# A change to a kernel

A Trainium2 kernel in raw Bass. Each change is traced through the code before it is run; then its result is given, and at the end why.

## The inputs

From the reference program:

~~~python
D_MODEL = 1024
BATCH = 1
SEQ = 256
DEPTH = 2
N_MIXERS = 4
D_FF = 2816
EPS = 1e-6
S5_GROUP = 16
S5_GROUPS = D_MODEL // S5_GROUP
S5_STATE = 64
DT_MIN = 1e-3
DT_MAX = 1e-1
CONV_W = 31
GM_CHUNK = 128
GM_E = 2 * D_MODEL
GM_HEADS = 8
HEAD_DIM = 64
AT_HEADS = D_MODEL // HEAD_DIM
PATTERNS = ((128, 1), (512, 4), (2048, 16))
N_PATTERNS = len(PATTERNS)
BLOCK = 128
NUM_BUCKETS = 32
MAX_DISTANCE = 2048
N_A_LAYERS = DEPTH // 2
N_B_LAYERS = DEPTH - N_A_LAYERS
ALPHA = (2.0 * DEPTH) ** 0.25
BETA = (8.0 * DEPTH) ** -0.25
LN_EPS = 1e-5
NEG_INF = -1e30
RET_HEADS = 4
RET_QK_DIM = D_MODEL // RET_HEADS
RET_V_DIM = 2 * D_MODEL // RET_HEADS
RET_CHUNK = 128
RET_IN = 2 * RET_HEADS * RET_QK_DIM + 2 * RET_HEADS * RET_V_DIM
NSA_HEADS = 16
NSA_GROUPS = 4
NSA_REP = NSA_HEADS // NSA_GROUPS
NSA_HEAD_DIM = D_MODEL // NSA_HEADS
N_BRANCH = 3
CMP_STRIDE = 16
CMP_LEN = 2 * CMP_STRIDE
CMP_HIDDEN = 256
SLC_BLOCK = 64
SLC_TOPK = 16
WINDOW = 512
Q_BLOCK = 128
PEER_HEADS = 8
def setup_inputs(seed=0):
    out = dict(first_inputs(seed))
    for name, value in second_inputs(seed + 1).items():
        if name != "x":
            out[name + "_2"] = value
    return out
def setup_inputs(seed=0):
    import zlib
    import numpy as np
    out = dict(_drawn_inputs(seed))
    spreads = {}
    factors = {'s5_a_re': 200.0,
     's5_b_glu': 8.0,
     'cv_b_in': 6.198,
     'cv_dw_b': 3.854,
     'cv_ln_b': 6.541,
     'cv_b_out': 4.499,
     'ada_b_2': 3.247,
     'kv_ada_b_2': 29.218,
     'cmp_pe_2': 8.0,
     'cmp_b1_2': 64.0,
     's5_a_im': 15.884,
     's5_log_dt': 15.933,
     's5_b_re': 23.762,
     's5_b_im': 24.406,
     's5_c_re': 23.658,
     's5_c_im': 24.693}
    for name, (base, spread) in spreads.items():
        noise = np.random.default_rng([zlib.crc32(name.encode()), seed]).standard_normal(out[name].shape)
        drawn = base * np.exp(spread * noise) if base else spread * noise
        out[name] = jnp.asarray(drawn.astype(out[name].dtype))
    for name, factor in factors.items():
        out[name] = (out[name] * factor).astype(out[name].dtype)
    return out
~~~

## The kernel

This version passes the check below. Parts that the changes do not touch are left out, as marked.

~~~python
from contextlib import ExitStack, contextmanager, nullcontext
import numpy as np
import concourse.bass as bass
from concourse import mybir
ALU = mybir.AluOpType
ACT = mybir.ActivationFunctionType
AX = mybir.AxisListType
F32 = mybir.dt.float32
F32R = mybir.dt.float32r
U32 = mybir.dt.uint32
I32 = mybir.dt.int32
P = 128
D = 1024
KC = D // P
# ... lines 15 to 17 left out
TILE = 1024
RING = 4
HALVES = 4
HALF = TILE // 2
# ... lines 22 to 26 left out
RH, RDK, RDV = 4, 256, 512
# ... lines 28 to 31 left out
PH, PK, PTOP = 8, 128, 16
ON_VECTOR, ON_GPSIMD, ON_SCALAR = (0, 1), (2,), (3,)
HELD = 40
EXTRA = 17
KEPT = HELD + EXTRA
# ... lines 37 to 43 stand in the diff
HELD_EXP = 28
STATE, GH = 64, 16
# ... lines 46 to 49 left out
MOD_ROWS = 16
# ... lines 51 to 66 left out
class Ring:
    def __init__(self, k, total):
        self.k, self.total = k, total
        self.landed = [k.nc.alloc_semaphore(f"landed{j}") for j in range(RING)]
        self.hi_done = k.nc.alloc_semaphore("hi_done")
        self.lo_done = k.nc.alloc_semaphore("lo_done")
        self.used = k.nc.alloc_semaphore("used")
# ... lines 74 to 76 left out
        first = self.next
        self.next += n
        return first
    def part(self, n, half, lo):
        return self.k.parts[:, (2 * n + half) % HALVES, lo, :]
    def raw(self, n, half):
        return self.k.ring[:, n % RING, half * HALF:(half + 1) * HALF]
    def wait_split(self, pe, n, half, i=0):
        pe.wait_ge(self.lo_done, 2 * n + half + 1 + 2 * RING * i)
    def wait_used(self, eng, n, more=0):
        eng.wait_ge(self.used, 2 * n + 2 + 2 * more)
    def split_hi(self, act, n, i=0, halves=(0, 1)):
        act.wait_ge(self.landed[n % RING], 16 * (n // RING + 1) + 16 * i)
        for half in halves:
            if not known(i) or n >= 2:
                act.wait_ge(self.used, 2 * n + half - HALVES + 1 + 2 * RING * i)
            act.activation(self.part(n, half, 0), self.raw(n, half), ACT.Copy).then_inc(self.hi_done, 1)
    def split_lo(self, v, n, i=0, halves=(0, 1)):
        for half in halves:
            v.wait_ge(self.hi_done, 2 * n + half + 1 + 2 * RING * i)
            v.tensor_tensor(self.part(n, half, 1), self.raw(n, half), self.part(n, half, 0).bitcast(F32),
                            ALU.subtract).then_inc(self.lo_done, 1)
    def lo_parts(self, eng, first, begin, end):
        if begin:
            eng.wait_ge(self.lo_done, 2 * (first + begin))
# ... lines 102 to 104 left out
    def stream(self, sp, early=(), late=()):
# ... lines 106 to 110 left out
        def load(n, i=0):
            if not known(i) or n >= RING:
                sp.wait_ge(self.lo_done, 2 * (n - RING) + 2 + 2 * RING * i)
            sp.dma_start(self.k.ring[:, n % RING, :], self.k.dram["wts"][n + i * RING]).then_inc(self.landed[n % RING], 16)
# ... lines 115 to 135 left out
def stage(k, names):
# ... lines 137 to 142 left out
        def _(pool):
            pool.drain()
    numbers = sorted(x.num for x in sems.values())
    begin = 0
    for at in range(1, len(numbers) + 1):
# ... lines 148 to 174 left out
        first = full * unroll
    else:
        first = unroll
# ... lines 178 to 180 left out
    at = COLS[name]
    return k.cols[:, at + i:at + i + 1] if known(i) else k.cols[:, bass.ds(i + at, 1)]
def bc(ap, shape):
    return ap.broadcast_to(shape)
# ... lines 185 to 187 left out
        def _(sp):
            k.w.stream(sp)
        @block.tensor
        def _(pe):
            for c2 in range(KC // 2):
                for c in (2 * c2, 2 * c2 + 1):
                    for tt in range(TT):
                        at = (c % 2) * T + tt * P
                        last = pe.transpose(k.ps[:, 4 + c2, at:at + P], src[:, tt, c * P:(c + 1) * P], k.ident[:, :])
                last.then_inc(s["turned"], 1)
        two = lambda ap: ap.rearrange("p (c t) -> p c t", c=2)
        @block.scalar
        def _(act):
            for c2 in range(KC // 2):
                act.wait_ge(s["turned"], c2 + 1)
                act.activation(k.hT[:, 0, 2 * c2:2 * c2 + 2, :], two(k.ps[:, 4 + c2, :]), ACT.Copy).then_inc(s["hi"], 1)
        @block.vector
        def _(v):
            for c2 in range(KC // 2):
                v.wait_ge(s["hi"], c2 + 1)
                v.tensor_tensor(k.hT[:, 1, 2 * c2:2 * c2 + 2, :], two(k.ps[:, 4 + c2, :]),
                                k.hT[:, 0, 2 * c2:2 * c2 + 2, :].bitcast(F32), ALU.subtract)
# ... lines 210 to 213 left out
        def _(sp):
            k.w.stream(sp)
        @block.scalar
        def _(act):
            for h in range(2):
                c = slice(h * n // 2, (h + 1) * n // 2)
                act.activation(dst[0][:, c], src[:, c], ACT.Copy).then_inc(s["hi"], 1)
        @block.vector
        def _(v):
            for h in range(2):
                c = slice(h * n // 2, (h + 1) * n // 2)
                v.wait_ge(s["hi"], h + 1)
                v.tensor_tensor(dst[1][:, c], src[:, c], dst[0][:, c].bitcast(F32), ALU.subtract)
def part(k, lo, n, m):
    return k.hT[:, lo, :, :].rearrange("p c t -> p (c t)")[:, 0:n * m].rearrange("p (c t) -> p c t", c=n)
def products(pe, out, a, b, start, stop):
    for x, y in ((0, 0), (0, 1), (1, 0)):
        last = pe.matmul(out, a(x), b(y), start=start and x + y == 0, stop=stop and x == 1)
    return last
class LastNorm:
    def __init__(self, k, gate, ln_g, ln_b, out):
        self.k, self.gate, self.ln_g, self.ln_b, self.out = k, gate, ln_g, ln_b, out
    def leave(self, s, block, last):
        k, gate, ln_g, ln_b, out = self.k, self.gate, self.ln_g, self.ln_b, self.out
        leaving = Leaving(k, s, last)
# ... lines 239 to 244 left out
        def _(sp):
            sp.dma_start(k.row[:, 0, :], k.dram["rows"][ROWS[ln_g]]).then_inc(s["g_in"], 16)
            sp.dma_start(k.row[:, 1, :], k.dram["rows"][ROWS[ln_b]]).then_inc(s["b_in"], 16)
            for n, (tt, cols) in enumerate(pieces):
                sp.wait_ge(s["l_normed"], n + 1)
                sp.dma_start(rows[:, tt, cols], k.x[:, tt, cols]).then_inc(s["out_done"], 16)
            sp.wait_ge(s["out_done"], 16 * len(pieces))
        @block.scalar
        def _(act):
            for tt in range(TT):
                act.wait_ge(s["l_moments"], tt + 1)
                act.activation(root(tt), aggr(tt)[:, 1:2], ACT.Sqrt, bias=k.eps[:, 2:3]).then_inc(s["l_rooted"], 1)
        @block.vector
        def _(v):
# ... lines 259 to 280 left out
            def finish(tt, cols):
                v.scalar_tensor_tensor(k.x[:, tt, cols], k.tmp[:, tt, cols], inverse(tt), k.row[:, 1, cols],
                                       ALU.mult, ALU.add).then_inc(s["l_normed"], 1)
# ... lines 284 to 298 left out
LEAVE_SEMS = (" rows_in l_biased l_squared l_bias l_gained l_rooted l_updated l_xsquared l_xbias l_xrooted l_normed"
              " l_moments l_inverse l_dve g_in b_in out_done")
class Leaving:
    def __init__(self, k, s, last):
        self.k, self.s, self.last = k, s, last
    def ready(self, eng, tt, half):
        if tt == 0:
            eng.wait_ge(self.s["rows_in"], half + 1)
        else:
            eng.wait_ge(self.k.w.used, 2 * self.last + half + 1)
    def warm(self, pe, n):
        k = self.k
        for j in range(n):
            pe.matmul(k.ps[:, 6, :], k.gatedT[:, 0, 0, 0:P], k.gatedT[:, 0, :, :].rearrange("p a n -> p (a n)"),
                      start=True, stop=True)
class PostNorm:
    def __init__(self, k, s, leaving, coef, biased=False):
        self.k, self.s, self.leaving, self.coef, self.biased = k, s, leaving, coef, biased
    def at(self, n):
        return self.k.stat[:, n:n + 1]
# ... lines 319 to 359 left out
class Entry:
# ... lines 361 to 365 left out
    def turned(self, kc):
        return self.k.ps[:, self.bank[kc], (kc % 2) * T:(kc % 2) * T + T]
    def leave(self, s, block, last):
        k = self.k
        self.left = True
        leaving = Leaving(k, s, last)
        norm = PostNorm(k, s, leaving, self.coef, self.bias)
        at = norm.at
# ... lines 374 to 379 stand in the diff
                           accum_out=at(10)).then_inc(s["l_xsquared"], 1)
            act.wait_ge(s["l_xsquared"], 1)
# ... lines 382 to 390 left out
        def _(v):
# ... lines 392 to 395 left out
            norm.gains(v, 1)
# ... lines 397 to 412 stand in the diff
        @block.scalar
        def _(act):
            for n in range(done, 2):
                k.w.split_hi(act, first + n)
            for kc in range(KC):
                act.wait_ge(s["e_turned"], self.banks(kc))
                act.activation(k.hT[:, 0, kc, :], self.turned(kc), ACT.Copy, scale=col(k, "norm_pre", pre * KC + kc)).then_inc(s["e_hi"], 1)
        @block.vector
        def _(v):
            st = Steps(v, s["e_dve"])
# ... lines 423 to 434 stand in the diff
                if self.of_bank(kc) == kc + 1:
                    last.then_inc(s["e_turned"], 1)
# ... lines 437 to 440 left out
    def enter(self, s, block, first, done):
# ... lines 442 to 451 left out
        turned = lambda kc: k.ps[:, bank[kc], (kc % 2) * T:(kc % 2) * T + T]
# ... lines 453 to 455 left out
        def _(act):
# ... lines 457 to 476 left out
            for kc in range(KC):
                act.wait_ge(s["e_turned"], banks(kc))
                act.activation(k.hT[:, 0, kc, :], turned(kc), ACT.Copy, scale=col(k, "norm_pre", pre * KC + kc)).then_inc(s["e_hi"], 1)
        @block.vector
        def _(v):
# ... lines 482 to 509 left out
            for tt in range(TT):
                v.wait_ge(s["e_rooted"], rooted + tt + 1)
                st.link(v.reciprocal(inv_x(tt), root_x(tt)))
                v.tensor_scalar(k.tmp[:, tt, :], k.x[:, tt, :], inv_x(tt), None, ALU.mult).then_inc(s["e_normed"], 1)
            for kc in range(KC):
                v.wait_ge(s["e_hi"], of_bank(kc))
                v.scalar_tensor_tensor(k.hT[:, 1, kc, :], turned(kc), col(k, "norm_pre", pre * KC + kc),
                                       k.hT[:, 0, kc, :].bitcast(F32), ALU.mult, ALU.subtract).then_inc(s["e_lo"], 1)
        @block.tensor
        def _(pe):
            warm(k, pe, first, WARM if post else 0)
            for tt in range(TT):
                pe.wait_ge(s["e_normed"], tt + 1)
                for kc in range(KC):
                    last = pe.transpose(turned(kc)[:, tt * P:(tt + 1) * P], k.tmp[:, tt, kc * P:(kc + 1) * P], k.ident[:, :])
                    if tt == TT - 1 and of_bank(kc) == kc + 1:
                        last.then_inc(s["e_turned"], 1)
def ln_row(k, n):
    return k.big[:, 28672 + 1024 * n:29696 + 1024 * n]
def ln_loads(k, gate, which=None):
    loads = [(ln_row(k, 0), bc(k.mod_rows[gate:gate + 1, :], [P, D]))]
    if which:
        loads += [(ln_row(k, 1), k.dram["rows"][ROWS["ln_g" + which]]), (ln_row(k, 2), k.dram["rows"][ROWS["ln_b" + which]])]
    return loads
class ModEntry:
    sems = "e_gained e_squared e_rooted e_updated e_inverse e_normed e_turned e_value e_odd e_hi e_lo e_dve e_rows"
    def __init__(self, k, norm, ln=True, coef=1.0, more=None):
        self.k, self.norm, self.ln, self.coef, self.more = k, norm, ln, coef, more
        self.left = False
    def leave(self, s, block, last):
        k = self.k
        self.left = True
        leaving = Leaving(k, s, last)
        norm = PostNorm(k, s, leaving, self.coef)
        half = norm.half
        root, inv, off = (lambda tt, at=at: k.stat[:, at + tt:at + tt + 1] for at in (4, 8, 10))
        aggr = lambda tt: k.stat[:, 12 + 2 * tt:14 + 2 * tt]
        stats = lambda tt: k.stat[:, 16 + 12 * tt:28 + 12 * tt]
        @block.scalar
# ... lines 549 to 554 stand in the diff
                act.wait_ge(s["l_moments"], tt + 1)
                act.activation(root(tt), aggr(tt)[:, 1:2], ACT.Sqrt, bias=k.eps[:, 2:3]).then_inc(s["l_rooted"], 1)
# ... lines 557 to 562 stand in the diff
            v.wait_ge(k.w.early, k.w.n_early)
            if not self.ln:
                for tt in range(TT):
                    norm.gains(v, tt)
                    norm.update(v, st, tt, WHOLE)
                return
            def gated(tt):
                for h in range(2):
                    leaving.ready(v, tt, h)
                    st.done(v.tensor_tensor(half(k.tmp[:, tt, :], h), k.ps[:, 2 * tt + h, :], half(ln_row(k, 0), h), ALU.mult))
            def moments(tt):
                st.wait()
                st.link(v.scalar_tensor_tensor(k.x[:, tt, :], k.x[:, tt, :], ALPHA, k.tmp[:, tt, :], ALU.mult, ALU.add))
# ... lines 576 to 588 left out
        def _(pe):
            leaving.warm(pe, LEAVE_WARM)
            if self.ln:
# ... lines 592 to 598 stand in the diff
    def value(self, kc):
        return self.k.tmp[:, kc // 4, (kc % 4) * T:(kc % 4) * T + T]
    def enter(self, s, block, first, done):
# ... lines 602 to 607 left out
        half = lambda ap, h: ap[:, h * HALF:(h + 1) * HALF]
        yg = lambda tt: k.big[:, 2048 + 1024 * tt:3072 + 1024 * tt]
        @block.scalar
        def _(act):
# ... lines 612 to 631 left out
            def high(kc):
# ... lines 633 to 636 left out
                act.activation(k.hT[:, 0, kc, :], self.value(kc), ACT.Copy).then_inc(s["e_hi"], 1)
# ... lines 638 to 645 left out
        def _(v):
            st = Steps(v, s["e_dve"])
            if self.left:
                if ln:
                    st.link(v.reciprocal(inv(1), root(1)))
# ... lines 651 to 656 stand in the diff
                        st.done(v.tensor_tensor(half(k.tmp[:, tt, :], h), k.ps[:, 2 * tt + h, :], half(ln_row(k, 0), h), ALU.mult))
                def moments(tt):
                    st.wait()
                    st.link(v.scalar_tensor_tensor(k.x[:, tt, :], k.x[:, tt, :], ALPHA, k.tmp[:, tt, :], ALU.mult, ALU.add))
# ... lines 661 to 675 left out
                v.tensor_scalar(k.x[:, 1, :], k.x[:, 1, :], aggr(1)[:, 0:1], inv(1), ALU.subtract, ALU.mult).then_inc(s["e_normed"], 1)
# ... lines 677 to 690 left out
            for kc in range(KC):
# ... lines 692 to 696 left out
                v.tensor_tensor(k.hT[:, 1, kc, :], self.value(kc), k.hT[:, 0, kc, :].bitcast(F32), ALU.subtract).then_inc(s["e_lo"], 1)
# ... lines 698 to 728 left out
class SplitEntry:
# ... lines 730 to 732 left out
    def enter(self, s, block, first, done):
        k, src, other = self.k, self.src, self.other
        @block.scalar
        def _(act):
# ... lines 737 to 743 left out
            for kc in range(KC):
# ... lines 745 to 748 left out
                act.activation(k.hT[:, 0, kc, :], src[:, kc, :], ACT.Copy).then_inc(s["e_hi"], 1)
# ... lines 750 to 752 left out
        def _(v):
# ... lines 754 to 760 left out
            for kc in range(KC):
# ... lines 762 to 764 left out
                v.tensor_tensor(k.hT[:, 1, kc, :], src[:, kc, :], k.hT[:, 0, kc, :].bitcast(F32), ALU.subtract).then_inc(s["e_lo"], 1)
def warm(k, pe, tile, n):
    hi = k.w.part(tile, 0, 0)
    for j in range(n):
        pe.matmul(k.ps[:, 6 + j % 2, :], hi[:, 0:P], hi, start=True, stop=True)
def splitting(k, block, first, n, after=None, act_first=None, entry=None, ahead=0, beside=None, leave=None):
# ... lines 771 to 810 left out
def column_quarter(k, pe, n, out, quarter):
    half = quarter // 2
    if quarter % 2 == 0:
        k.w.wait_split(pe, n, half)
    for kc in (2 * quarter, 2 * quarter + 1):
        q = kc % (KC // 2)
        last = products(pe, out, lambda lo: k.w.part(n, half, lo)[:, q * P:(q + 1) * P],
                        lambda lo: k.hT[:, lo, kc, :], start=kc == 0, stop=kc == KC - 1)
    if quarter % 2:
        last.then_inc(k.w.used, 1)
    return last
def column_product(k, pe, n, out, i=0, columns=None):
    for half in range(2):
# ... lines 824 to 830 left out
        last.then_inc(k.w.used, 1)
def paired_column_product(k, pe, n, out, i=0, columns=None):
    for half in range(2):
        k.w.wait_split(pe, n, half, i)
        for q in range(KC // 2):
            kc = half * (KC // 2) + q
            hi, lo = (k.w.part(n, half, p)[:, q * P:(q + 1) * P] for p in range(2))
# ... lines 838 to 845 left out
        last.then_inc(k.w.used, 1)
def row_product(k, pe, n, out, lhsT, start, stop, i=0):
    for half in range(2):
        k.w.wait_split(pe, n, half, i)
        for tt in range(TT):
            last = products(pe, out(tt, half), lambda lo: lhsT(lo, tt), lambda lo: k.w.part(n, half, lo), start, stop)
        last.then_inc(k.w.used, 1)
def last_row_products(k, pe, tiles, out, s):
    for tt in range(TT):
        for at, (n, lhsT, gated) in enumerate(tiles):
            if tt == 0 and gated:
                pe.wait_ge(*gated)
            for half in range(2):
                if tt == 0:
                    k.w.wait_split(pe, n, half)
                last = products(pe, out(tt, half), lambda lo: lhsT(lo, tt), lambda lo: k.w.part(n, half, lo), False,
                                at == len(tiles) - 1)
                if tt == TT - 1:
# ... lines 864 to 877 stand in the diff
        if entry:
            entry.enter(s, block, first, k.w.split_before(first))
        @block.sync
        def _(sp):
            k.w.stream(sp, early)
        @block.tensor
        def _(pe):
            def tile(f, j, i):
                if not known(f) or f >= 4:
                    pe.wait_ge(s["stored"], f - 3)
                column_product(k, pe, first + j, k.ps[:, 4 + j % 4, 0:T], i,
                               s["e_lo"] if entry and known(f) and f == 0 else None)
            rounds(pe, n, RING, tile)
        def after(act, f):
            k.w.wait_used(act, first + f)
            evacuate(act, f, k.ps[:, 4 + f % 4, 0:T]).then_inc(s["stored"], 1)
            if entry and entry.more and f < KC:
                entry.more_columns(act, s, f)
        def finished(v, f):
            if f >= 3:
                v.wait_ge(s["stored"], f - 2)
                finish(v, f - 3)
        beside = finished if finish else (lambda v, f: entry.rows(v, s, f)) if isinstance(entry, ModEntry) else None
        splitting(k, block, first, n, after, entry=entry, ahead=ahead, beside=beside)
def project_rows(k, groups=1, evacuate=None, start=True, stop=True, ahead=0, late=(), entry=None, beside=None, leave=None):
    n = KC * groups
    first = k.w.take(n)
    with stage(k, "stored beside " + (entry.sems if entry else "") + (LEAVE_SEMS if leave else "")) as (s, block):
# ... lines 906 to 908 left out
        def _(sp):
            k.w.stream(sp, (), late)
        @block.tensor
        def _(pe):
            for f in range(n - 2 if leave else n):
                g, kc = f // KC, f % KC
                if g >= 2 and kc == 0:
                    pe.wait_ge(s["stored"], 4 * (g - 1))
# ... lines 917 to 921 left out
            if leave:
                last_row_products(k, pe, [(first + f, lambda lo, tt, f=f: k.hT[:, lo, f, tt * P:(tt + 1) * P],
                                           (s["e_lo"], f + 1)) for f in (n - 2, n - 1)],
                                  lambda tt, half: k.ps[:, 2 * tt + half, :], s)
        def after(act, f):
            if f % KC == KC - 1:
                g = f // KC
                k.w.wait_used(act, first + f)
                for tt in range(TT):
                    for half in range(2):
                        evacuate(act, g, tt, half, k.ps[:, 4 * (g % 2) + 2 * tt + half, :]).then_inc(s["stored"], 1)
# ... lines 933 to 941 stand in the diff
    def __init__(self, k, first_row, rows, at):
# ... lines 943 to 946 left out
        at = MOD_AT + D * (m % MOD_BUFS)
# ... lines 948 to 963 left out
        kc, acc = m % KC, self.acc[m // KC]
# ... lines 965 to 984 left out
class ModSums:
# ... lines 986 to 989 left out
        self.first = self.rows[0][0]
# ... lines 991 to 1002 left out
        for kc in range(KC):
# ... lines 1004 to 1008 left out
        for half in range(2):
# ... lines 1010 to 1021 left out
    def stored(self, sp):
        sp.wait_ge(self.s["m_stored"], 16 * len(self.gates))
# ... lines 1024 to 1043 left out
        self.first = k.w.take(n)
    def tensor(self, pe, last=False):
# ... lines 1046 to 1064 left out
    first = k.w.take(items)
    @block.sync
    def _(sp):
        k.w.stream(sp)
    @block.tensor
    def _(pe):
        def item(f, j, i):
            if known(f) and f == 0:
                summed(pe)
            pe.wait_ge(s["held"], f + 1)
            row_product(k, pe, first + j, lambda tt, half: k.ps[:, 2 * tt + half, :],
                        lambda lo, tt: k.gatedT[:, j % 2, lo, tt * P:(tt + 1) * P], known(f) and f == 0, False, i)
        rounds(pe, items, RING, item)
    @block.scalar
    def _(act):
        def item(f, j, i):
            if known(f):
                gelus(act, f)
            k.w.split_hi(act, first + j, i)
        rounds(act, items, RING, item)
    @block.vector
    def _(v):
        def item(f, j, i):
            k.w.split_lo(v, first + j, i)
            if known(f):
                weights(v, f)
        lo_in_order(v)
        rounds(v, items, RING, item)
# ... lines 1093 to 1105 left out
def gated_mlp(k, items, ups, func, factor, early=(), start=True, beside=None, entry=None, ahead=0, late=(), paired=True, within=None, ready=None, leave=None):
# ... lines 1107 to 1112 left out
    n_tiles = per * items
    first = k.w.take(n_tiles)
# ... lines 1115 to 1120 left out
    with (nullcontext(within) if within else stage(k, " ".join(names))) as (s, block):
# ... lines 1122 to 1124 left out
        def _(sp):
            k.w.stream(sp, early, late)
# ... lines 1127 to 1252 left out
        def _(pool):
            def item(f, j, i):
# ... lines 1255 to 1259 left out
                pool.tensor_tensor(k.gatedT[:, j % 2, 0, :], k.acted[:, j % 2, :], bc(k.iota[:, 0:1], [P, T]),
                                   ALU.subtract).then_inc(s["gated_hi"], 1)
                pool.wait_ge(s["gated_hi"], f + 1)
                pool.tensor_tensor(k.gatedT[:, j % 2, 1, :], k.acted[:, j % 2, :], k.gatedT[:, j % 2, 0, :].bitcast(F32),
                                   ALU.subtract).then_inc(s["gated"], 1)
# ... lines 1265 to 1272 stand in the diff
    factor = (lambda f, j: k.other[:, j % 2, :]) if paired else (lambda f, j: k.ps[:, 4 + j % 4, T:2 * T])
    gated_mlp(k, FF // P, 2, ACT.Silu, factor, early, beside=beside, entry=entry, ahead=ahead,
              late=row_loads(k, f"post{i}{2 * j}") if ahead else (), paired=paired, leave=leave)
# ... lines 1276 to 1284 left out
        self.turned = [of_tiles(10240 + 4096 * n) for n in range(2)]
# ... lines 1286 to 1296 left out
        self.mult = picks[:, 512:768]
        self.work = [big[:, 0:512], big[:, 512:1024], acted]
        self.z = [big[:, 1024:1536], big[:, 1536:2048]]
class ScanTables:
# ... lines 1301 to 1303 left out
        self.k, self.par, self.at = k, s5_par(k), ScanLayout(k)
# ... lines 1305 to 1341 left out
    def place(self, act, s, b, part):
# ... lines 1343 to 1346 left out
        for dst, at, h in self.places[b]:
            ps = slice(64 * h, 64 * h + 64)
            act.activation(dst[part][ps, :, at:at + GH], self.sums[b % 2][part][ps], ACT.Copy).then_inc(s["placed"], 1)
# ... lines 1350 to 1356 left out
    def work(self, v, s):
        k, par, at = self.k, self.par, self.at
        st = Steps(v, s["table"])
        q = lambda n: par[:, n, :]
        tt = lambda o, a, b, op: st.link(v.tensor_tensor(q(o), q(a), q(b), op))
# ... lines 1362 to 1450 left out
        for n in range(6):
            m = 1 << n
            lo, hi = slice(0, m), slice(m, 2 * m)
# ... lines 1454 to 1479 left out
def s5(k, entry, leave):
    at = ScanLayout(k)
    into, turned, outof, inner, chunks = at.into, at.turned, at.outof, at.inner, at.chunks
    cols_of = lambda name, n: k.cols[:, COLS[name]:COLS[name] + n]
    first = k.w.take(KC)
    with stage(k, "stored g_turned g_act g_dve moved " + entry.sems) as (s, block):
# ... lines 1486 to 1488 left out
        def _(sp):
            k.w.stream(sp)
# ... lines 1491 to 1503 left out
        def put(n):
            part, g = batches[n]
# ... lines 1506 to 1509 left out
        splitting(k, block, first, KC, after, entry=entry)
        to = chunks.rearrange("p (c j) q -> p c j q", j=4)
# ... lines 1512 to 1514 left out
        def _(act):
            act.wait_ge(s["stored"], KC)
            for n in range(0, 16, 2):
                act.wait_ge(s["g_turned"], n + 1)
                act.activation(*put(n), ACT.Copy).then_inc(s["g_act"], 1)
                act.activation(*moves(KC - 2)[n], ACT.Copy)
        @block.vector
        def _(v):
            v.wait_ge(s["stored"], KC)
            for n in range(1, 16, 2):
                v.wait_ge(s["g_turned"], n + 1)
                v.tensor_copy(*put(n)).then_inc(s["g_dve"], 1)
                v.tensor_copy(*moves(KC - 2)[n])
        @block.gpsimd
        def _(pool):
            st = Steps(pool, s["moved"])
            for h in range(2):
                st.link(pool.tensor_tensor(at.skip[h].rearrange("p (s h) -> p s h", h=32), bc(cols_of("eye4", 32).unsqueeze(1), [P, 16, 32]),
                                   bc(cols_of("s5_d4", ST)[:, 16 * h:16 * h + 16].unsqueeze(2), [P, 16, 32]), ALU.mult))
            st.link(pool.memset(at.mult, 0.0))
            for c in range(0, KC - 2, 2):
                pool.wait_ge(s["stored"], c + 2)
                for move in moves(c):
                    st.link(pool.tensor_copy(*move))
# ... lines 1539 to 1541 left out
        def _(sp):
            k.w.stream(sp)
# ... lines 1544 to 1680 left out
    def gate(v, f):
# ... lines 1682 to 1684 left out
    project_rows(k, ahead=1, late=row_loads(k, "post01"), entry=SplitEntry(k, yT), leave=leave)
# ... lines 1686 to 1689 left out
def conv(k, mods, entry, leave):
# ... lines 1691 to 1708 left out
    n_tiles = 2 * KC
    first = k.w.take(n_tiles)
    done = k.w.split_before(first)
    names = "stored zero_v zero_p gated_v gated_p tap_v product tap_p diagonal tap_t chunk_v chunk_p chunk_t mean_in centred squared_ var_in rooted inverse normed "
    with stage(k, names + Entry.sems + " " + MOD_SEMS) as (s, block):
        entry.enter(s, block, first, done)
        mod = ModSums(k, mods, big[0:MOD_ROWS, 26624:27648], 6, (N_RET, N_PEER0, N_KV, N_NSA), s)
        k.w.split_to = first + n_tiles
        @block.sync
        def _(sp):
            k.w.stream(sp)
            mod.stored(sp)
# ... lines 1721 to 1726 left out
            pe.wait_ge(s["stored"], n_tiles)
# ... lines 1728 to 1751 left out
        def _(act):
            def store(f):
                c, gate = f // 2, f % 2
# ... lines 1755 to 1779 left out
            work, ahead = products_(), diagonals()
# ... lines 1781 to 1822 left out
        def _(v):
# ... lines 1824 to 1827 left out
            def taps():
                for m, c in enumerate(CONV_VECTOR):
                    acc = lambda p, m=m: sums_v[:, 2 * (m % 2) + p, :]
                    v.wait_ge(s["stored"], 2 * c + 2)
# ... lines 1832 to 1849 left out
            for c in range(KC):
                if c == 0:
                    v.wait_ge(s["mean_in"], 1)
                v.tensor_tensor(z[:, c, :], z[:, c, :], mean, ALU.subtract).then_inc(s["centred"], 1)
# ... lines 1854 to 1860 left out
        def _(pool):
# ... lines 1862 to 1865 left out
            def gated(c):
                pool.wait_ge(s["stored"], 2 * c + 2)
                pool.tensor_tensor(zp[:, c, PAD:L], a[:, c, :], g[:, c, :], ALU.mult).then_inc(s["gated_p"], 1)
            gated(CONV_GPSIMD[0])
            for m, c in enumerate(CONV_GPSIMD):
# ... lines 1871 to 1879 left out
                        gated(later[CONV_GATED.index(n)])
                pool.wait_ge(s["tap_p"], (m + 1) * (TAPS - 2))
# ... lines 1882 to 1888 stand in the diff
    qk = view(4096, 16, T)
    val = view(8192, TT, 2048)
    gate = view(12288, TT, 2048)
    dec = view(20480, RH, 384)
    rope = view(22016, 2, T)
    half = view(22528, 4, T)
    project_columns(k, 16, lambda act, f, ps: act.activation(raw[:, f, :], ps, ACT.Copy),
                    [(dec, k.dram["decay"]), (rope, k.dram["rope"])], entry=entry)
# ... lines 1897 to 1902 left out
    cos, sin = (bc(rope[:, n, :].unsqueeze(1), [P, 4, T]) for n in range(2))
    def rotate(v, sem, f):
# ... lines 1905 to 1908 left out
        x1, x2 = pairs(raw)[:, 0, heads], pairs(raw)[:, 1, heads]
        y1, y2 = pairs(qk)[:, 0, heads], pairs(qk)[:, 1, heads]
        out, a, b, op = ((y1, x1, cos, ALU.mult), (half, x2, sin, ALU.mult), (y1, y1, half, ALU.subtract),
                         (y2, x2, cos, ALU.mult), (half, x1, sin, ALU.mult), (y2, y2, half, ALU.add))[n % 6]
        if n:
# ... lines 1914 to 1921 stand in the diff
    prob = view(24576, RH, 384)
    n_tiles = 2 * KC
    first = k.w.take(n_tiles)
    done = k.w.split_before(first)
    k.w.split_to = first + n_tiles + 1
# ... lines 1927 to 1932 left out
    columns = lambda h, tt: out[:, tt, 512 * h:512 * h + 512]
# ... lines 1934 to 1940 stand in the diff
            k.w.stream(sp, (), ln_loads(k, 2, "00"))
            mod.stored(sp)
        @block.tensor
        def _(pe):
            def score(h):
                for c in range(2):
                    pe.matmul(k.ps[:, h, 0:T], qk[:, 8 + 2 * h + c, 0:P], qk[:, 2 * h + c, :], start=c == 0, stop=c == 1)
                for c in range(2):
                    last = pe.matmul(k.ps[:, h, T:T + P], qk[:, 8 + 2 * h + c, P:T], qk[:, 2 * h + c, P:T],
                                     start=c == 0, stop=c == 1)
                last.then_inc(s["scored"], 1)
            def attend(h):
                pe.wait_ge(s["decayed"], h + 1)
                if h >= 2:
                    pe.wait_ge(s["lo"], 4 * (h - 1))
# ... lines 1956 to 1966 left out
            def project(kc):
                pe.wait_ge(s["lo"], kc + 1)
# ... lines 1969 to 1990 left out
            turn(2)
# ... lines 1992 to 1999 stand in the diff
                act.wait_ge(s["moments"], h + 1)
# ... lines 2001 to 2006 left out
            def columns_hi(h):
                act.wait_ge(s["turned"], h + 1)
                for kc in range(4 * h, 4 * h + 4):
                    if kc >= KC:
                        k.w.wait_used(act, first + kc - KC)
                    act.activation(k.hT[:, 0, kc % KC, :], turned(kc), ACT.Copy).then_inc(s["hi"], 1)
            def weights(begin, end):
                for f in range(max(begin, done), end):
                    k.w.split_hi(act, first + f)
            weights(0, 2)
            scale(0)
            mod.scalar(act, lambda: columns_hi(0))
            scale(1)
            weights(2, 3)
            columns_hi(1)
            weights(3, 5)
            scale(2)
            weights(5, 7)
            columns_hi(2)
# ... lines 2026 to 2039 stand in the diff
            st = Steps(v, s["dve"])
            for h in range(RH):
                v.wait_ge(s["scored"], h + 1)
                v.tensor_tensor(prob[:, h, :], k.ps[:, h, 0:384], dec[:, h, :], ALU.mult).then_inc(s["decayed"], 1)
            def moments(h):
# ... lines 2045 to 2055 left out
                for tt in range(TT):
                    v.scalar_tensor_tensor(columns(h, tt), k.ps[:, bank(h, tt), :], aggr(h, tt)[:, 0:1],
                                           gate[:, tt, 512 * h:512 * h + 512], ALU.subtract, ALU.mult).then_inc(s["centred"], 1)
# ... lines 2059 to 2061 left out
            def columns_lo(h):
                for kc in range(4 * h, 4 * h + 4):
                    v.wait_ge(s["hi"], 2 * (kc // 2) + 2)
                    v.tensor_tensor(k.hT[:, 1, kc % KC, :], turned(kc), k.hT[:, 0, kc % KC, :].bitcast(F32),
                                    ALU.subtract).then_inc(s["lo"], 1)
# ... lines 2067 to 2069 left out
            columns_lo(1)
            moments(2)
# ... lines 2072 to 2077 stand in the diff
def peer(k, layer, entry, late, ahead, leave):
    big = k.big
# ... lines 2080 to 2098 left out
    W = big.rearrange("p (i t) -> p i t", i=PK)
# ... lines 2100 to 2104 left out
    iota = k.ps[:, 7, 0:P]
    with stage(k, PEER_SEMS) as (s, block):
        beside = HeldUps(k, HELD, func, W[:, PK - HELD:, :], 6, s)
        extra = k.w.take(EXTRA)
        @block.sync
        def _(sp):
            k.w.stream(sp)
        @block.gpsimd
        def _(pool):
            beside.lo_parts(pool, 0, HELD)
            k.w.split_lo(pool, extra)
        @block.tensor
        def _(pe):
            for tt in range(TT):
                for g in range(4):
                    if tt:
                        pe.wait_ge(s["stored"], g + 1)
# ... lines 2122 to 2133 left out
        def _(act):
            for n in range(8):
# ... lines 2136 to 2138 left out
                act.activation(sc_[:, n // 4, 4 * (n % 4):4 * (n % 4) + 4, :].rearrange("p c n -> p (c n)"),
                               k.ps[:, n % 4, :], ACT.Copy).then_inc(s["stored"], 1)
# ... lines 2141 to 2147 left out
        def _(v):
            st = Steps(v, s["dve"])
            def best16(rows, stored=None):
                for n, (r, vo, io) in enumerate(rows):
                    if stored is not None and n % 4 == 0:
                        v.wait_ge(s["stored"], stored + n // 4 + 1)
# ... lines 2154 to 2277 left out
        def _(pool):
            pool.wait_ge(s["picks_in"], 1)
            for g in range(groups):
                if g >= 2:
                    pool.wait_ge(s["scattered"], g - 1)
                second(pool, k.iota[:, :], g, on_gpsimd(g)).then_inc(s["second_p"], 1)
                if g % 4 in (1, 2) and g // 4 + 1 < EXTRA:
                    k.w.split_lo(pool, extra + g // 4 + 1, 0, (g % 4 - 1,))
# ... lines 2286 to 2368 left out
    project_columns(k, 16, keep, entry=entry, ahead=1)
    first = k.w.take(4)
    with stage(k, "blocked") as (s, block):
        @block.sync
        def _(sp):
            k.w.stream(sp)
        @block.tensor
        def _(pe):
            for kc in range(KC):
                n, half = first + kc // 2, kc % 2
                k.w.wait_split(pe, n, half)
                for tt in range(TT):
                    last = products(pe, k.ps[:, tt, :], lambda lo: k.hT[:, lo, kc, tt * P:(tt + 1) * P],
                                    lambda lo: k.w.part(n, half, lo), kc == 0, kc == KC - 1)
                last.then_inc(k.w.used, 1)
# ... lines 2384 to 2388 left out
        splitting(k, block, first, 4, after, ahead=1)
        @block.vector
        def _(v):
            for c in range(2):
                for m in range(16):
                    v.tensor_scalar(blk[:, c, m, :].rearrange("p (g n) -> p g n", g=NG),
                                    kvs[:, 4 * c:4 * c + 4, 2 * m:2 * m + CS * (NCMP - 1) + 1:CS],
                                    col(k, "cmp_pe", 16 * c + m), None, ALU.add).then_inc(s["blocked"], 1)
    first = k.w.take(8)
# ... lines 2398 to 2403 left out
        def _(sp):
            sp.dma_start(w2k, k.dram["cmp_w2k"]).then_inc(s["w2_in"], 16)
            sp.dma_start(w2v, k.dram["cmp_w2v"]).then_inc(s["w2_in"], 16)
            k.w.stream(sp)
# ... lines 2408 to 2475 left out
def nsa(k, leave):
# ... lines 2477 to 2495 left out
    first = k.w.take(1)
    gate = lambda qt: gates[:, qt, :].rearrange("p (h b) -> p b h", b=3)
# ... lines 2498 to 2507 left out
    with stage(k, names) as (s, block):
        @block.sync
        def _(sp):
            k.w.stream(sp)
# ... lines 2512 to 2667 left out
        def _(act):
# ... lines 2669 to 2676 left out
            for i in range(n_items + 5):
# ... lines 2678 to 2695 left out
                if j >= 0 and j % 2 == 0 and j + 1 < n_items:
# ... lines 2697 to 2701 left out
                    last.then_inc(s["stored"], 1)
            k.w.split_hi(act, first + 1)
    project_rows(k, ahead=1, late=ln_loads(k, 10, "10"), entry=SplitEntry(k, oT), leave=leave)
def build(nc, dram, out, total):
    with ExitStack() as ctx:
# ... lines 2707 to 2713 left out
        k.hT = sb("hT", [P, 2, KC, T], F32R)
        k.parts = sb("parts", [P, HALVES, 2, HALF], F32R)
        k.tmp = sb("tmp", [P, TT, D])
        k.big_t = sb("big", [P, PK * T])
        k.big = k.big_t[:, :]
        k.ident = sb("ident", [P, P])
        k.iota = sb("iota", [P, P])
# ... lines 2721 to 2731 left out
        k.ps = ctx.enter_context(nc.psum_tensor("ps", [P, 8, 512], F32))
# ... lines 2733 to 2736 left out
        k.val = k.big[:, 15360:16384].rearrange("p (c n) -> p c n", c=TT)
        k.kcT = k.big[:, 15104:15164]
        k.vc = k.big[:, 14848:15104]
        with stage(k, "in_ par_in") as (s, block):
            @block.scalar
            def _(act):
                par = s5_par(k)
                for n in (A_RE, A_IM, DT):
                    act.dma_start(par[:, n, :], dram["s5_par"][n]).then_inc(s["par_in"], 16)
                act.wait_ge(s["in_"], 64)
                act.activation(k.c_act[:, :], k.cols[:, COLS["c"]:COLS["c"] + KC], ACT.Silu)
                act.wait_ge(s["par_in"], 48)
            @block.vector
            def _(v):
                v.memset(k.select[:, 0:MOD_ROWS - 1], 0.0)
                v.memset(k.select[:, MOD_ROWS - 1:MOD_ROWS], 1.0)
                v.memset(k.select[:, MOD_ROWS:], 0.0)
                for m in (*ScanLayout(k).cx, ScanLayout(k).turned[0]):
                    v.memset(m, 0.0)
                v.memset(k.eps[:, 0:1], EPS)
                v.memset(k.eps[:, 1:2], 4 * EPS)
                v.memset(k.eps[:, 2:3], LN_EPS)
            @block.gpsimd
            def _(pool):
                pool.memset(ScanLayout(k).turned[1], 0.0)
                pool.memset(ScanLayout(k).outof[0][:, 0:ST // 2, :], 0.0)
            @block.sync
            def _(sp):
                sp.dma_start(k.x[:, :, :], k.dram["x_in"].rearrange("(a p) n -> p a n", p=P)).then_inc(s["in_"], 16)
                sp.dma_start(k.cols[:, :], k.dram["cols_in"]).then_inc(s["in_"], 16)
                sp.dma_start(k.ident[:, :], k.dram["ident_in"]).then_inc(s["in_"], 16)
                sp.dma_start(k.iota[:, :], k.dram["iota_in"]).then_inc(s["in_"], 16)
                k.w.stream(sp)
                sp.wait_ge(s["in_"], 64)
# ... lines 2771 to 2783 stand in the diff
        for step in steps:
            step()
# ... lines 2786 to 2796 left out
def lay_out(a):
# ... lines 2798 to 2869 left out
    dec = np.zeros((P, RH, 384))
# ... lines 2871 to 2899 left out
~~~

## The check

Each version is built for the chip and then run in the instruction-level simulator with its race detector on. The run must end, and the outputs must be finite and agree with the reference within bounds. A version can fail by a data race, a semaphore race, a deadlock, NaN or inf, wrong values, a read of memory that it has not written, or a refusal by the build. The simulator fills memory that was never written with NaN and refuses most reads of bytes that still belong to an earlier tile.

## Change 1, to the kernel above

~~~diff
--- before.py
+++ after.py
@@ -37,7 +37,7 @@
 PAIRS = ((0, 1, 16), (1, 2, 8), (3, 2, 4), (5, 3, 2), (8, 8, 1))
 N_PAIRS = sum(na * nb for _, na, nb in PAIRS)
 WARM, WARM_LN = 22, 24
-LEAVE_WARM = 18
+LEAVE_WARM = 20
 GATES = (2, 5, 10, 13)
 N_RET, N_PEER0, N_KV, N_NSA, N_PEER1 = range(5)
 NORMS = ((1, 0, None), (4, 3, 0), (7, 6, 1), (9, 8, 1), (12, 11, 2))
@@ -374,6 +374,7 @@
         @block.scalar
         def _(act):
             norm.squares(act, 0)
+            k.w.split_hi(act, last + 1)
             norm.squares(act, 1)
             act.wait_ge(s["l_updated"], 1)
             act.activation(k.ps[:, 4:6, :].rearrange("p b n -> p (b n)"), k.x[:, 0, :], ACT.Square, scale=1.0 / 32,
@@ -397,16 +398,12 @@
             norm.update(v, st, 1, IN_HALVES)
             v.wait_ge(s["l_xrooted"], 1)
             st.link(v.reciprocal(at(16), at(14)))
-            v.tensor_scalar(k.tmp[:, 0, :], k.x[:, 0, :], at(16), None, ALU.mult).then_inc(s["l_normed"], 1)
+            v.tensor_scalar(k.tmp[:, 0, :], k.x[:, 0, :], at(16), None, ALU.mult)
             v.wait_ge(s["l_xsquared"], 2)
             v.tensor_scalar(at(13), at(11), 1.0, EPS, ALU.mult, ALU.add).then_inc(s["l_xbias"], 1)
         @block.tensor
         def _(pe):
             leaving.warm(pe, LEAVE_WARM)
-            pe.wait_ge(s["l_normed"], 1)
-            for kc in range(KC):
-                pe.transpose(self.turned(kc)[:, 0:P], k.tmp[:, 0, kc * P:(kc + 1) * P], k.ident[:, :])
-            leaving.warm(pe, 2)
     def enter_left(self, s, block, first, done):
         k, pre = self.k, self.pre
         root, inv = k.stat[:, 15:16], k.stat[:, 17:18]
@@ -423,12 +420,15 @@
             st.link(v.reciprocal(inv, root))
             for cols in IN_HALVES:
                 v.tensor_scalar(k.tmp[:, 1, cols], k.x[:, 1, cols], inv, None, ALU.mult).then_inc(s["e_normed"], 1)
+            k.w.split_lo(v, first)
             for kc in range(KC):
                 v.wait_ge(s["e_hi"], self.of_bank(kc))
                 v.scalar_tensor_tensor(k.hT[:, 1, kc, :], self.turned(kc), col(k, "norm_pre", pre * KC + kc),
                                        k.hT[:, 0, kc, :].bitcast(F32), ALU.mult, ALU.subtract).then_inc(s["e_lo"], 1)
         @block.tensor
         def _(pe):
+            for kc in range(KC):
+                pe.transpose(self.turned(kc)[:, 0:P], k.tmp[:, 0, kc * P:(kc + 1) * P], k.ident[:, :])
             for kc in range(KC):
                 pe.wait_ge(s["e_normed"], 1 + kc // (KC // 2))
                 last = pe.transpose(self.turned(kc)[:, P:T], k.tmp[:, 1, kc * P:(kc + 1) * P], k.ident[:, :])
@@ -549,6 +549,7 @@
         def _(act):
             if not self.ln:
                 norm.squares(act, 0)
+                k.w.split_hi(act, last + 1)
                 norm.squares(act, 1)
                 return
             for tt in range(TT):
@@ -557,6 +558,7 @@
                 if tt == 0:
                     act.wait_ge(s["l_inverse"], 1)
                     act.activation(k.x[:, 0, :], k.x[:, 0, :], ACT.Identity, scale=inv(0), bias=off(0)).then_inc(s["l_normed"], 1)
+                    k.w.split_hi(act, last + 1)
         @block.vector
         def _(v):
             st = Steps(v, s["l_dve"])
@@ -592,7 +594,6 @@
                 pe.wait_ge(s["l_normed"], 1)
                 for kc in range(KC):
                     pe.transpose(self.turned(kc)[:, 0:P], k.x[:, 0, kc * P:(kc + 1) * P], k.ident[:, :])
-                leaving.warm(pe, 4)
     def turned(self, kc):
         at = kc // 2 % 2 * T
         return self.k.ps[:, kc // 4 + kc % 2 * 2, at:at + T]
@@ -651,6 +652,7 @@
                     for cols in IN_HALVES:
                         v.tensor_scalar(k.x[:, 1, cols], k.x[:, 1, cols], aggr(1)[:, 0:1], inv(1), ALU.subtract,
                                         ALU.mult).then_inc(s["e_normed"], 1)
+                k.w.split_lo(v, first)
             elif ln:
                 def gated(tt):
                     for h in range(2):
@@ -864,14 +866,6 @@
                     last.then_inc(k.w.used, 1)
                 elif at == len(tiles) - 1:
                     last.then_inc(s["rows_in"], 1)
-def split_ahead(k, pool, n):
-    pool.wait_ge(k.w.landed[n % RING], 16 * (n // RING + 1))
-    for half in range(2):
-        pool.wait_ge(k.w.used, 2 * n + half - HALVES + 1)
-        pool.tensor_tensor(k.w.part(n, half, 0), k.w.raw(n, half), bc(k.iota[:, 0:1], [P, HALF]),
-                           ALU.subtract).then_inc(k.w.hi_done, 1)
-    pool.wait_ge(k.w.lo_done, 2 * n)
-    k.w.split_lo(pool, n)
 def project_columns(k, n, evacuate, early=(), entry=None, ahead=0, finish=None):
     first = k.w.take(n)
     with stage(k, "stored " + (entry.sems if entry else "")) as (s, block):
@@ -933,9 +927,6 @@
         splitting(k, block, first, n, after if evacuate else None, ahead=ahead, entry=entry,
                   beside=beside and (lambda v, f: beside(v, s["beside"], f)), leave=leave)
         if leave:
-            @block.gpsimd
-            def _(pool):
-                split_ahead(k, pool, first + n)
             leave.leave(s, block, first + n - 1)
 class ModAccumulation:
     sems = "mod_bias mod_used mod_landed0 mod_landed1 mod_landed2 mod_landed3"
@@ -1265,8 +1256,6 @@
             if beside:
                 beside.gpsimd(pool, s)
             rounds(pool, items, BODY, item)
-            if ahead and leave:
-                split_ahead(k, pool, first + n_tiles)
         if leave:
             leave.leave(s, block, first + n_tiles - 1)
 def ffn(k, i, j, entry, leave, early=(), beside=None, ahead=1, paired=True):
@@ -1882,7 +1871,7 @@
                 pool.tensor_tensor(z[:, c, :], z[:, c, :], acc(1), ALU.add).then_inc(s["chunk_p"], 1)
             mod.gpsimd(pool)
     project_rows(k, ahead=1, late=row_loads(k, "post11", "cv_b_out"), entry=SplitEntry(k, sq), leave=leave)
-def retention(k, mods, entry):
+def retention(k, mods, entry, leave):
     big = k.big
     view = lambda at, c, n: big[:, at:at + c * n].rearrange("p (c t) -> p c t", c=c)
     raw = view(0, 16, T)
@@ -1914,8 +1903,8 @@
             v.wait_ge(sem, n)
         v.tensor_tensor(out, a, b, op).then_inc(sem, 1)
     project_rows(k, 4, store, ahead=1, beside=rotate)
-    retention_core(k, mods, qk, val, gate, dec)
-def retention_core(k, mods, qk, val, gate, dec):
+    retention_core(k, mods, qk, val, gate, dec, leave)
+def retention_core(k, mods, qk, val, gate, dec, leave):
     big = k.big
     view = lambda at, c, n: big[:, at:at + c * n].rearrange("p (c t) -> p c t", c=c)
     out = view(0, TT, 2048)
@@ -1934,7 +1923,7 @@
     def turned(kc):
         return k.ps[:, bank(kc // 4, kc % 4 // 2), kc % 2 * T:kc % 2 * T + T]
     names = "scored decayed summed moments rooted inverted centred scaled turned hi lo dve " + MOD_SEMS
-    with stage(k, names) as (s, block):
+    with stage(k, names + LEAVE_SEMS) as (s, block):
         mod = ModSums(k, mods, k.tmp[0:MOD_ROWS, 0, :], 0, (N_PEER1,), s)
         @block.sync
         def _(sp):
@@ -1992,8 +1981,11 @@
             project(6)
             project(7)
             turn(3)
-            for kc in range(KC, n_tiles):
+            for kc in range(KC, n_tiles - 2):
                 project(kc)
+            last_row_products(k, pe, [(first + kc, lambda lo, tt, kc=kc: k.hT[:, lo, kc % KC, tt * P:(tt + 1) * P],
+                                       (s["lo"], kc + 1)) for kc in (n_tiles - 2, n_tiles - 1)],
+                              lambda tt, half: k.ps[:, 2 * tt + half, :], s)
         @block.scalar
         def _(act):
             def scale(h):
@@ -2026,14 +2018,14 @@
             scale(3)
             weights(7, 9)
             columns_hi(3)
-            weights(9, n_tiles + 1)
+            weights(9, n_tiles)
             load_root_table(k, act)
         @block.gpsimd
         def _(pool):
             for f in range(done, 2):
                 k.w.split_lo(pool, first + f)
             mod.gpsimd(pool)
-            for f in range(2, n_tiles + 1):
+            for f in range(2, n_tiles):
                 k.w.split_lo(pool, first + f)
         @block.vector
         def _(v):
@@ -2072,6 +2064,7 @@
             moments(3)
             columns_lo(2)
             columns_lo(3)
+        leave.leave(s, block, first + n_tiles - 1)
 PEER_SEMS = ("scored stored dve maxed exped picked turned picks_in " + HELD_SEMS +
              " placed first second_v second_p second_a far scattered act_stored weighted extra_done extra_gelu extra_weighted"
              " held_hi held activated multiplied gated_hi gated low_out up_sum" + LEAVE_SEMS)
@@ -2771,13 +2764,14 @@
         mods = [ModAccumulation(k, *rows) for rows in (MOD_FFN01, MOD_FFN10, MOD_FFN11)]
         to_s5, to_ffn01, to_ffn10, to_conv = Entry(k, 1, True, 0.5), Entry(k, 2, True), Entry(k, 3, True, 0.5), Entry(k, 4, True, 0.5)
         to_ffn11, to_ret = Entry(k, 5, True, bias=True), ModEntry(k, N_RET, ln=False, coef=0.5)
+        to_peer0 = ModEntry(k, N_PEER0)
         to_kv, to_peer1 = ModEntry(k, N_KV, more=(N_NSA, other_columns(k))), ModEntry(k, N_PEER1)
         steps = [
             lambda: ffn(k, 0, 0, Entry(k, 0), to_s5, beside=ScanTables(k), paired=False), lambda: s5(k, to_s5, to_ffn01),
             lambda: ffn(k, 0, 1, to_ffn01, to_ffn10, beside=mods[0]),
             lambda: ffn(k, 1, 0, to_ffn10, to_conv, beside=mods[1]), lambda: conv(k, mods[:2], to_conv, to_ffn11),
-            lambda: ffn(k, 1, 1, to_ffn11, to_ret, beside=mods[2]), lambda: retention(k, mods[2:], to_ret),
-            lambda: peer(k, 0, ModEntry(k, N_PEER0), ln_loads(k, 5, "01"), 1, to_kv),
+            lambda: ffn(k, 1, 1, to_ffn11, to_ret, beside=mods[2]), lambda: retention(k, mods[2:], to_ret, to_peer0),
+            lambda: peer(k, 0, to_peer0, ln_loads(k, 5, "01"), 1, to_kv),
             lambda: (shared_kv(k, to_kv), nsa(k, to_peer1)),
             lambda: peer(k, 1, to_peer1, ln_loads(k, 13), 0, LastNorm(k, ln_row(k, 0), "ln_g11", "ln_b11", out)),
         ]
~~~

### Trace

1. Hunks in order.
- `LEAVE_WARM` 18 to 20: two more matmuls into bank 6.
- `Entry.leave` ACT: adds `split_hi(act, last + 1)`; touches `parts`, `ring`, `landed`, `used`, `hi_done`.
- `Entry.leave` DVE/PE: drops the `l_normed` increment, the eight transposes of `k.tmp[:, 0]` and `warm(pe, 2)`.
- `enter_left`: DVE adds `split_lo(v, first)`; PE gains the eight transposes of `k.tmp[:, 0]`, with no wait.
- `ModEntry.leave` ACT: `split_hi(act, last + 1)` in both the non-ln and ln branches.
- `ModEntry.leave` PE: drops `warm(pe, 4)`.
- `ModEntry.enter`, left branch: adds `split_lo(v, first)`.
- `split_ahead` and its two calls on GpSimd are removed.
- `retention`, `retention_core`: gain `leave`, `LEAVE_SEMS`, `last_row_products` for kc 14 and 15, split loops end at `n_tiles`, `leave.leave(...)` at the end.
- `build`: `to_peer0` is shared by `retention` and `peer` layer 0.

2. Does `split_hi(act, last + 1)` overwrite a `parts` slot that PE still reads? With L = `last`, n = L+1. `part(n, half)` is slot (2L+2+half) % 4, the slots of tile L-1. The wait is `used >= 2n + half - 4 + 1` = 2L-1 for half 0 and 2L for half 1. In `last_row_products` the `used` increments come only at tt = 1, in order (L-1,0), (L-1,1), (L,0), (L,1), giving 2L-1, 2L, 2L+1, 2L+2 from a start of 2L-2. The Trainium skill, "TensorE: Matmul & The Clock Gate", states that matmuls start and end in program order, so these increments also cover the tt = 0 reads. The slot is free at each write.

3. Can ACT block at that new wait? PE needs `lo_done` for tiles L-1 and L and its gates, all issued before the leave code on each engine. `landed[n % 4]` needs the load of L+1, which waits `lo_done >= 2(L-3)+2`, long met. The removed `split_ahead` waited on the same `landed` value, so the load was already in this stage. In the ln branch the split follows the `l_normed` increment, so PE's transposes are not held behind it; only `root(1)` is delayed. No cycle forms.

4. `hi_done` now comes from ACT. Earlier hi increments of the stage are on ACT in program order (`weights(...)` in `retention_core`), so the count reaches 2n+1, 2n+2 in tile order. `split_lo(v, first)` waits `hi_done >= 2*first + half + 1`, matched by these increments from the stage before.

5. Removed waits of `split_ahead`: `landed`, `used` (both kept inside `split_hi`) and `pool.wait_ge(k.w.lo_done, 2 * n)`. Can `lo_done` be incremented out of order by two engines? Earlier lo parts finished in the previous stage. In `enter_left` the DVE code for `first` precedes the stage's own DVE split code for first+1 (`splitting` in `s5`), since `entry.enter` is called before it. A GpSimd lo split at the start of the next stage would lack an order, but the printed ones (`range(done, 2)` in `retention_core`, `beside.lo_parts(pool, 0, HELD)` in `peer`) follow `project_rows` and `project_columns` with no `leave`. The body of `splitting` is left out.

6. Is each tile's lo part made exactly once? `done` counts tile `first` as split because `split_to` includes it. Each object with `left = True` enters the next stage: `to_s5` through `to_ffn11` via `enter_left`, `to_ret`, `to_peer0`, `to_kv`, `to_peer1` via the `if self.left` branch. The added line has the indentation of `if ln:`, so `to_ret` with `ln=False` also splits. `Entry(k, 0)` never leaves and does not run it. `LastNorm` comes with `ahead` 0 and splits nothing. In `retention_core`, `split_to = first + 17`; ACT does hi for tiles up to first+15, the leave does first+16, and `to_peer0.enter` does its lo. The counts agree.

7. Does the later lo part stall the ring or PE? The load of first+4 waits `lo_done >= 2*first + 2`, now met early in the entering stage. PE's `wait_split` for `first` follows its transposes, some of which wait on `e_normed`; where DVE issues `e_normed`, it does so before `split_lo`, and `split_lo` waits only on a count already reached. `raw(first)` stays in its slot until then.

8. The moved transposes read `k.tmp[:, 0]`, written by DVE in the leaving stage, with no semaphore. They rely on the stage boundary. `stage` prints `pool.drain()` and a semaphore-clearing loop; the rest is left out. In `s5`, the final ACT and DVE `moves` copies carry no increment and the stage ends, which shows what a boundary is expected to give, yet the ordering lines themselves are not printed. The destination banks `self.bank[kc]` are left out too. With the transposes gone, the ACT `Square` into `k.ps[:, 4:6]` loses a PSUM neighbour in the leaving stage. `e_turned` still rides on the later tt = 1 transposes, which complete after the tt = 0 ones.

9. `retention_core` tail. `last_row_products` uses `start=False`, continuing the sums of `project(kc)`, with output banks 2*tt+half = 0..3. Gates are `lo >= 15` and `lo >= 16`, as in `project`. `hT[:, 0, 6]` and `hT[:, 0, 7]` are written by `columns_hi(3)` after `wait_used(first+6)`, `(first+7)`, and `hT[:, 1, 6]` and `hT[:, 1, 7]` by `columns_lo(3)` after its wait on `hi`. `rows_in` increments at tt = 0 of the last tile: twice. The output banks of `project` are left out; the old non-left `gated` read `k.ps[:, 2 * tt + h, :]`, the same banks.

10. `ModEntry.leave` for `to_peer0`, ln true. DVE waits `k.w.early` for `ln_loads(k, 2, "00")`, passed as `late` in this stage, as `nsa` does with `ln_loads(k, 10, "10")`. `gated(0)` waits `rows_in` 1, 2 and reads banks 0, 1 while PE writes banks 2, 3. `gated(1)` waits `used >= 2L+1`, `2L+2`. It writes `k.tmp[:, 0]`, which `ModSums` uses at partitions 0:16, stored by DMA. Is that write ordered after the store? Only `mod.stored(sp)` waits on `m_stored`; who else is ordered behind it is in left-out lines. `k.stat` is also shared with retention's moments, within 4 to 27: DVE's use is earlier, and ACT's `scale(3)` precedes `columns_hi(3)`, which gates `lo`, which gates `rows_in`.

11. `leaving.warm` in `retention_core` writes bank 6 with no wait. Does retention still read it? `turned(kc)` readers are ACT `columns_hi(3)` and DVE `columns_lo(3)`; PE waited `lo >= 16`, which follows `hi >= 16`. Both readers are complete. PE's transposes into `ModEntry.turned` banks 0..3 wait `l_normed`; whether that follows `gated(1)` is in lines 576 to 588, left out, and is the same code path for `to_kv`. `gatedT` was written by earlier `ffn` stages.

12. Names: `LEAVE_SEMS` begins with a space and its names differ from `summed`, `moments`, `rooted`, `lo`. Sixteen more semaphores in one stage is small against the 256 on the core, of which some are reserved.

13. Weighing. The ring counts, slots and waits close on printed lines. Open points, by rank: the write of `k.tmp[:, 0]` in `gated(0)` against the `ModSums` store, possible only and undecided by the printed code; the unguarded read of `k.tmp[:, 0]` across the stage boundary. The riskiest new access that can be traced is ACT's write to `part(last + 1)`, closed by `act.wait_ge(self.used, 2 * n + half - HALVES + 1 ...)`. The forecast is a pass, with a data race the likeliest alternative.

Verdict before the run: it passes the check (chance of passing: 62 in 100).

### Result

The version failed with a data race.

~~~text
RaceCondition: Single-core race (core 0)
WRITE(tmp) without proper synchronization with prior op READ(tmp) that updates m_stored_14 to 16, but this WRITE only waited on m_stored_14 >= 0 since its last clear or decrement (4 increments before that are not counted). The prior op is SDMA packets on HWDGE queue of Activation (qActDynamicHW) engines 0 (#135 on engine 0).
Prior Instruction I-14264 : ACT DMACopy wait:S[m_out_14]>=2 out=[dt.float32@mod_rows_set+10240:[[1024, 1], [1, 1024]]] in=[dt.float32@tmp_set:[[2048, 1], [1, 1024]]] queue=qActDynamicHW mode=Copy oob_is_err=True cce_op=AluOpType.bypass single_packet=False ant_dge_precooked=True  update:S[m_stored_14]+=16
Current Instruction I-14565 : DVE TensorTensor wait:S[rows_in_14]>=1 out=[dt.float32@tmp_set:[[2048, 128], [1, 512]]] in=[dt.float32@ps_set:[[4096, 128], [1, 512]], dt.float32@big_set+28672:[[32768, 128], [1, 512]]] op=AluOpType.mult  update:S[l_dve_14]++1
~~~

## Trying a fix

Step 10 found it: the prior DMACopy I-14264 reads `tmp` and raises `m_stored_14` to 16; I-14565, the first half of `gated(0)`, waits only for `rows_in_14`. DVE must wait for the full store count before the new `leave.leave`; `mod.stored(v)` supplies that in retention alone.

~~~diff
--- before.py
+++ after.py
@@ -2065,4 +2065,5 @@
             columns_lo(2)
             columns_lo(3)
+            mod.stored(v)
         leave.leave(s, block, first + n_tiles - 1)
 PEER_SEMS = ("scored stored dve maxed exped picked turned picks_in " + HELD_SEMS +
~~~

`mod.stored(v)` waits for the same full count as `mod.stored(sp)`, and DVE's leave code follows it in program order, so the DMA has read `tmp` before the write. The store was already completed in this stage without that code, so a deadlock is unlikely. A second race in the tail or in the entry to `peer`, which the stop may have hidden, is the main risk; `to_kv` and `to_peer1` use similar paths, so a pass is likelier. Chance of passing: 80 in 100.

The patched version passed the check.

The pass confirms that the full-count wait on DVE removes the reported race; the patched version was not run on a chip. It cures the fault and keeps the change whole. DVE gives up starting its leave code before the store has landed. In the try, "waits only for `rows_in_14`" is that instruction's own wait: `leave` also has `v.wait_ge(k.w.early, k.w.n_early)`.

## Why change 1 failed

A compute engine's write to bytes that an earlier DMA reads must be ordered after that DMA's completion. The Trainium skill, "DMA: Bandwidth & Descriptors", gives the completion semaphore as that ordering, so a chip has no guarantee either: a late DMA could store overwritten values in `mod_rows`. Before the change the gated write stood in `ModEntry.enter`, one stage later, behind `mod.stored(sp)` and the stage end.

The trace in hindsight. Step 10 stood on the fault and left it open: "Only `mod.stored(sp)` waits on `m_stored`; who else is ordered behind it is in left-out lines." The printed code pointed the other way: `stored` waits on the one engine passed to it, both printed calls in the failing version pass `sp`, and the waits that `leave` prints before `gated(0)` are on `k.w.early` and `rows_in`. Before the change no printed line of that stage wrote `k.tmp[:, 0]` after the store, so the old code showed no reason to hold such a wait on DVE, and the diff adds none.

Step 13 ranked this first among the open points, yet called it "possible only and undecided by the printed code" and chose a pass. In step 10, "It writes `k.tmp[:, 0]`" follows a sentence on `gated(1)`, which writes `k.tmp[:, 1]`; the write to `k.tmp[:, 0]` is that of `gated(0)`, as step 13 has it. Step 12 miscounted: `LEAVE_SEMS` holds seventeen names, not sixteen, which has no bearing on the race. Step 8's concern, the moved transposes with no wait, stands unchanged in the patched version, so the simulator accepts it.

To carry over. When code from the next stage is pulled into the current one, check each buffer it writes against this stage's DMA readers, and find a wait on the DMA's semaphore on the writing engine or on a chain leading to it. A wait on the sync engine alone does not order DVE.
